# A change to a kernel

A Trainium2 kernel in raw Bass. Each change is traced through the code before it is run; then its result is given, and at the end why.

## The inputs

From the reference program:

~~~python
D_MODEL = 1024
BATCH = 1
SEQ = 512
DEPTH = 1
D_CONV = D_MODEL
CONV_K = 3
HEAD_DIM = 64
N_HEADS = D_MODEL // HEAD_DIM
N_KV_HEADS = 4
GROUP = N_HEADS // N_KV_HEADS
D_ATTN = N_HEADS * HEAD_DIM
D_KV = N_KV_HEADS * HEAD_DIM
WINDOW = 128
BLOCK = 128
ROPE_THETA = 10000.0
D_FF = 2816
N_MOD = 9
EPS = 1e-6
ADA_INIT = 0.5
NEG_INF = -1e30
IN_SPLITS = [D_CONV, D_CONV, D_CONV, D_ATTN, D_KV, D_KV, D_MODEL, D_MODEL]
IN_OFFSETS = [int(o) for o in np.cumsum(IN_SPLITS)[:-1]]
D_IN = int(sum(IN_SPLITS))
MIX_WIDTH = D_MODEL
NSA_WIDTH = MIX_WIDTH // 2
NSA_HEAD_DIM = 64
NSA_HEADS = NSA_WIDTH // NSA_HEAD_DIM
NSA_KV_HEADS = 2
NSA_GROUP = NSA_HEADS // NSA_KV_HEADS
NSA_KV_WIDTH = NSA_KV_HEADS * NSA_HEAD_DIM
CMP_STRIDE = 16
CMP_BLOCK = 2 * CMP_STRIDE
CMP_HIDDEN = 4 * NSA_HEAD_DIM
SEL_BLOCK = 64
N_SELECT = 16
WINDOW_2 = 512
Q_BLOCK = 128
FORCED_SCORE = 1.0e4
MLSTM_WIDTH = MIX_WIDTH - NSA_WIDTH
MLSTM_HEADS = 4
MLSTM_V_DIM = MLSTM_WIDTH // MLSTM_HEADS
def setup_inputs(seed=0):
    out = dict(first_inputs(seed))
    for name, value in second_inputs(seed + 1).items():
        if name != "x":
            out[name + "_2"] = value
    return out
def setup_inputs(seed=0):
    import zlib
    import numpy as np
    out = dict(_drawn_inputs(seed))
    spreads = {}
    factors = {'g_ffn1': 4.738,
     'sinks': 8.0,
     'g_ffn2': 4.909,
     'cmp_pos_k_2': 52.788,
     'cmp_pos_v_2': 7.582,
     'conv_b_2': 6.631,
     'mlstm_norm_2': 3.897,
     'mix_norm_post_2': 3.607,
     'xattn_norm_pre_2': 4.443,
     'mem_norm_2': 2.742,
     'xattn_norm_post_2': 13.285,
     'ffn_norm_pre_2': 11.202,
     'ffn_norm_post_2': 22.535}
    for name, (base, spread) in spreads.items():
        noise = np.random.default_rng([zlib.crc32(name.encode()), seed]).standard_normal(out[name].shape)
        drawn = base * np.exp(spread * noise) if base else spread * noise
        out[name] = __import__('jax').numpy.asarray(drawn.astype(out[name].dtype))
    for name, factor in factors.items():
        out[name] = (out[name] * factor).astype(out[name].dtype)
    return out
~~~

## The kernel

This version passes the check below. Parts that the changes do not touch are left out, as marked.

~~~python
from contextlib import ExitStack
import numpy as np
import concourse.bass as bass
from concourse import mybir
F32 = mybir.dt.float32
F32R = mybir.dt.float32r
ALU = mybir.AluOpType
ACT = mybir.ActivationFunctionType
AX = mybir.AxisListType.X
P = 128
S = 512
D = 1024
DT = D // P
NT = S // P
FF = 2816
FT = FF // P
MEM = 256
HD = 64
# ... lines 19 to 27 left out
AT, NB = {}, 0
for _name, _n in SECTIONS:
    AT[_name] = NB
# ... lines 31 to 33 left out
ADA_BLOCKS = 9 * DT // 2
ADA_FIRST = 8
# ... lines 36 to 41 left out
def used(b):
    return b + START + 1 - (4 if not isinstance(b, int) else sum(c <= b for c in CMP))
# ... lines 44 to 51 left out
CONSTS = (("ident", 128), ("rot", 128), ("swap", 128), ("tri", 512), ("cos", 512), ("sin", 512),
# ... lines 53 to 57 left out
NDIST = S + P
class Joined:
    def __init__(self, first, second):
        self.first, self.second = first, second
    def __getitem__(self, at):
        rows, t, cut = at
        return (self.first if t < NT else self.second)[rows, t, cut]
class Steps:
    def __init__(self, sem, names):
        self.sem, self.names, self.given = sem, names, 0
        assert len(set(names)) == len(names)
    def one(self, name):
        assert self.names[self.given] == name, (name, self.names[self.given])
        self.given += 1
        return 1
    def at(self, name):
        return self.names.index(name) + 1
def build(nc, ten):
    ctx = ExitStack()
    with ctx:
        def sem(name):
            return ctx.enter_context(nc.semaphore(name))
        def alloc(stack, name, shape, dt=F32):
            return stack.enter_context(nc.sbuf_tensor(name, shape, dt))
# ... lines 82 to 87 stand in the diff
        halfnorm = sb("halfnorm", [P, 4])
        c_act = sb("c_act", [P, DT])
# ... lines 90 to 94 left out
        with ExitStack() as s:
            t_hi3 = alloc(s, "t_hi3", [P, 3, 4, 256], F32R)
        x = sb("x", [P, DT, S])
        with ExitStack() as s:
            ada_slots = [alloc(s, f"ada_slot{b}", [P, 2, D]) for b in range(4)]
        with ExitStack() as s:
            tail_gain, tail_sq = alloc(s, "tail_gain", [P, DT, S]), alloc(s, "tail_sq", [P, 4, S])
        with ExitStack() as s:
# ... lines 103 to 109 left out
        with ExitStack() as s:
# ... lines 111 to 114 left out
        with ExitStack() as s:
# ... lines 116 to 119 left out
        with ExitStack() as s:
# ... lines 121 to 124 left out
        with ExitStack() as s:
            alloc(s, "consts_hole", [P, KAT["tri"]])
            s_lo31 = alloc(s, "s_lo31", [P, 3, 4, P], F32R)
# ... lines 128 to 133 stand in the diff
        ps = ctx.enter_context(nc.psum_tensor("ps", [P, 8, S], F32))
        nmx = [sb(f"nmx{k}", [P, 2]) for k in range(3)]
# ... lines 136 to 138 left out
        with ExitStack() as s:
# ... lines 140 to 143 left out
        with ExitStack() as s:
            hid_hi, hid_lo = alloc(s, "hid_hi", [P, 8, S], F32R), alloc(s, "hid_lo", [P, 8, S], F32R)
            y = alloc(s, "y", [P, DT, S])
            with ExitStack() as t:
# ... lines 148 to 151 left out
            with ExitStack() as t:
# ... lines 153 to 162 left out
            with ExitStack() as t:
# ... lines 164 to 171 left out
                with ExitStack() as r:
                    pt1 = [alloc(r, f"pt1_{k}", [P, 2, 256]) for k in range(2)]
                    sc1 = [alloc(r, f"sc1_{k}", [P, 2, 272]) for k in range(3)]
# ... lines 175 to 199 left out
        with ExitStack() as s:
# ... lines 201 to 219 left out
            mo = alloc(s, "mo", [P, 4, S])
            with ExitStack() as t:
                pt2 = [alloc(t, f"pt2_{k}", [P, 2, S]) for k in range(2)]
# ... lines 223 to 227 left out
                sc2 = [normed_pair, act32, square_pair]
# ... lines 229 to 237 left out
        with ExitStack() as s:
# ... lines 239 to 245 left out
            with ExitStack() as t:
                sc3 = [*(alloc(t, f"sc3_{k}", [P, 2, 256]) for k in range(2)), normed2[0]]
                pt3 = [alloc(t, "pt3", [P, 2, 256]), normed2[1]]
        ada_slots += ada_raw
        assert len(ada_slots) == ADA_FIRST
        scratch = nc.dram_tensor("bias_rows", (8, P, NDIST), F32, kind="Internal").ap()
        def col(name, i=0, n=1):
            return cols[:, CAT[name] + i:CAT[name] + i + n]
        def const(name, n=None):
            width = dict(CONSTS)[name] if n is None else n
# ... lines 256 to 269 left out
        block_done, block_used = sem("block_done"), sem("block_used")
# ... lines 271 to 296 left out
        scores_ready, biased, sink_set = sem("scores_ready"), sem("biased"), sem("sink_set")
        exp_done, probs_ready, turned = sem("exp_done"), sem("probs_ready"), sem("turned")
        pt_ready, pv_done = sem("pt_ready"), sem("pv_done")
        out_hi, out_lo = sem("out_hi"), sem("out_lo")
# ... lines 301 to 309 left out
        ca = Steps(sem("cmp_act"), ["gsig", "gT", "kvs", "hi0", "hi1", "hidden0", "mq", "hidden1",
# ... lines 311 to 332 left out
        items = [("local", j, n, 0) for j in range(8) for n in range(NT)]
        L1 = len(items)
        items += [("sparse", j, n, br) for j in range(4) for n in range(NT) for br in range(3)]
        L2 = len(items)
        items += [("cross", h, pair, 0) for h in range(4) for pair in range(2)]
        L3 = len(items)
        def nkeys(g):
            ph, j, n, br = items[g]
            if ph == "local":
                return 128 if n == 0 else 256
            if ph == "sparse":
# ... lines 344 to 358 stand in the diff
                return [(j, sums_bank(g))] if n == NT - 1 else []
            if ph == "sparse":
                return [(j, sums_bank(g))] if (n, br) == (NT - 1, 2) else []
            return [(2 * j + e, sums_bank(g) + e) for e in range(2)] if n == 1 else []
        outs_before = [sum(len(out_tiles(i)) for i in range(g)) for g in range(L3 + 1)]
        def fill_half(r):
            return r // 8, (r // 4) % 2, r % 4
        def fill_parts(g):
            ph, j, n, br = items[g]
            if ph == "local":
                return [g]
            r = 8 * j + 2 * n + br + 1
            return [r] if br and r < 32 else []
        def first_parts(g0):
            return range(2) if items[g0][0] == "sparse" else range(0)
        def hid_base(ffn, third):
            return ffn * FT + 8 * third + (8 if ffn else 0)
# ... lines 376 to 386 stand in the diff
        def nth(b):
            return SEVEN.index(b)
        def quad(k, row, column):
            bank = (2 * k, 2 * k + 1, 4 + 2 * k, 5 + 2 * k)[row]
            return ps[:, bank, HALF * column:HALF * column + HALF]
        def quad_row(k, row):
            bank = (2 * k, 2 * k + 1, 4 + 2 * k, 5 + 2 * k)[row]
            return ps[:, bank, :].rearrange("p (a n) -> p a n", a=2)
# ... lines 395 to 420 left out
        def _(sp):
# ... lines 422 to 462 left out
            late = (ADA_BLOCKS - ADA_FIRST) // 2
# ... lines 464 to 490 left out
        def _(pe):
# ... lines 492 to 515 left out
            def seven_products(p, k, idx, offset):
# ... lines 517 to 519 left out
                early, late = token_half(0), token_half(1)
                gate, up = slice(0, P), slice(P, 2 * P)
                w, s2, ahi, alo = (w_hi[k], w_lo[k]), (s_hi[k], s_lo[k]), act_hi, act_lo
                def product(out, left, right):
                    for t in range(4):
                        lh, ll = left(0, t), left(1, t)
                        rh, rl = right(0, t), right(1, t)
                        mm(out, lh, rh, t == 0, False)
                        mm(out, lh, rl, False, False)
                        last = mm(out, ll, rh, False, t == 3)
                    return last
# ... lines 531 to 548 left out
                product(quad(k, 0, 1), weight(0, up), tokens(0, late)).then_inc(block_done, 1)
            def last_block(b, hi, lo, tiles=DT, offset=0, begin=None):
                k = b % 2
                pe.wait_ge(split_lo, b + 1)
                pe.wait_ge(block_used, used(b) - START)
# ... lines 554 to 697 left out
            def token_tail(b, tiles):
# ... lines 699 to 723 left out
                for k in range(2):
                    pe.wait_ge(split_lo, b + k + 1)
                    pe.wait_ge(block_used, used(b + k) - START)
# ... lines 727 to 747 left out
            def ffn(idx, b0, act_base, offset=0, begin=None, paired=False, tail=False):
# ... lines 749 to 752 left out
                for third, n in enumerate(THIRDS):
                    s = (b0 + 12 * third) // 2
                    for first, end in gu_loops(n, ada):
# ... lines 756 to 770 left out
                        if g is not None:
# ... lines 772 to 784 left out
                            last_block(2 * s + 3, hid_hi, hid_lo, tiles=n, begin=begin)
                    g = next(groups, None)
# ... lines 787 to 793 stand in the diff
                    if c == 0 and u == 0:
                        pe.wait_ge(split_lo, b + 1)
                        if m:
                            pe.wait_ge(block_used, used(b - 1))
                    if c == 0 and u == 1:
                        pe.wait_ge(half_used, halves[0])
                    if AT["mv"] <= b < AT["mv"] + 2:
# ... lines 801 to 824 stand in the diff
                    for a in range(2):
                        out = scores_of(g, a)
                        half = slice(64 * a, 64 * a + 64)
                        cut = slice(n * P, n * P + P)
                        if ph == "local":
                            k0 = P * (n - 1) if n else 0
                            last = mm3(out, hid_hi[half, j, cut], hid_lo[half, j, cut],
                                       k1_hi[half, j // 4, k0:k0 + nk], k1_lo[half, j // 4, k0:k0 + nk])
                        elif ph == "sparse" and br == 0:
                            mm(out, nq_hi[half, j, cut].bitcast(F32), kcmp[half, 0:nk], True, False)
                            last = mm(out, nq_lo[half, j, cut].bitcast(F32), kcmp[half, 0:nk], False,
                                      True)
                        elif ph == "sparse":
                            last = mm3(out, nq_hi[half, j, cut], nq_lo[half, j, cut],
                                       kk_hi[half, br - 1, 0:nk], kk_lo[half, br - 1, 0:nk])
                        else:
                            i = 2 * n + a
                            cut = slice(i * P, i * P + P)
                            for e in range(2):
                                t = 2 * j + e
                                last = mm3(out, qx_hi[:, t, cut], qx_lo[:, t, cut], mn_hi[:, t, :],
                                           mn_lo[:, t, :], e == 0, e == 1)
# ... lines 847 to 854 stand in the diff
                                                       sc(g)[:, a, k:k + w], ident)
                    last.then_inc(turned, 1)
                def product(g):
                    ph, j, n, br = items[g]
                    pe.wait_ge(pt_ready, g + 1)
                    if ph == "cross":
                        if n == 0 and j >= 2:
                            pe.wait_ge(out_lo, outs_before[g] - 2)
                        for a in range(2):
                            m = (2 * n + a) * P
                            for e in range(2):
                                for i in range(2):
                                    f = j * 256 + e * P
                                    last = mm(ps[:, sums_bank(g) + e, m:m + P], vx[:, i, f:f + P],
                                              pt(g)[:, a, i * P:i * P + P], i == 0, i == 1)
                        last.then_inc(pv_done, 1)
# ... lines 871 to 878 stand in the diff
                            out = ps[64 * a:64 * a + 64, sums_bank(g), n * P:n * P + P]
                            if ph == "local":
                                f = (j // 4) * P + 64 * a
                                v = v1[:, (n - 1 if n else 0) + i, f:f + 64]
                                start, stop = i == 0, i == len(tiles) - 1
                            elif br == 0:
                                v = vcmp[0:w, 64 * a:64 * a + 64]
                                start, stop = True, False
                            else:
                                f = (br - 1) * P + 64 * a
                                v = vv[:, i, f:f + 64]
                                start, stop = False, br == 2 and i == len(tiles) - 1
# ... lines 891 to 918 stand in the diff
            for k in range(START):
# ... lines 920 to 923 left out
            for pair in range(4):
# ... lines 925 to 927 left out
                for first, end in ((0, S), (S, NDIST)):
                    for u in range(2):
                        rows = slice(64 * u, 64 * u + 33)
                        last = mm(ps[:, k + 2 * u + first // S, 0:end - first],
                                  relb[rows, 2 * pair + u, :], selector[rows, first:end])
# ... lines 933 to 974 left out
            pe.wait_ge(out_lo, outs_before[L1])
# ... lines 976 to 986 left out
            pe.wait_ge(block_used, used(AT["misc"]) - START)
# ... lines 988 to 992 left out
            def shift_forget():
                pe.wait_ge(block_used, used(AT["misc"]))
                mm(ps[0:P - FROW, 6, :], ident[:, FROW:P], irow[:]).then_inc(mp.sem, mp.one("shift"))
            block_tm(AT["vv"] // 2, 0, act_hi, act_lo, between=shift_forget)
            wait(ca, "gsig")
# ... lines 998 to 1001 left out
            pe.wait_ge(block_used, used(AT["kvc"]))
# ... lines 1003 to 1024 left out
            wait(ca, "kvs")
# ... lines 1026 to 1028 left out
            def query_piece(first, end):
                b = AT["nqb"]
                if first == 0:
                    pe.wait_ge(split_lo, b + 1)
                    pe.wait_ge(block_used, used(AT["mq"]))
# ... lines 1034 to 1043 left out
            wait(ca, "hidden1")
            wait(ca, "gT")
# ... lines 1046 to 1051 left out
            wait(ca, "hiddenT")
# ... lines 1053 to 1065 left out
            pe.wait_ge(block_used, used(AT["mk"]))
            def score(c):
                h, kb, e = mlstm_item(c)
                half = slice(64 * e, 64 * e + 64)
                mm(ps[:, SCORE_BANKS[c % 4], 0:S - kb * P], mqk[half, 2 + h // 2, kb * P:kb * P + P],
                   mqk[half, h // 2, kb * P:S]).then_inc(mp.sem, mp.one(f"scores{c}"))
            def maximum(h, bank):
                row = slice(32 * h, 32 * h + 1)
                mm(ps[:, bank, :], ones[row, :], frow[row, :]).then_inc(mp.sem, mp.one(f"max{h}"))
# ... lines 1075 to 1078 left out
            def mlstm_begin(i):
                if i == 0:
                    wait(md, "run")
                    pe.wait_ge(block_used, used(AT["mv"] + 1))
                    maximum(0, 7)
                if i == 1:
                    pe.wait_ge(biased, L2 - 1)
# ... lines 1086 to 1091 left out
            pe.wait_ge(pt_ready, L2)
            score(2)
            score(3)
            pe.wait_ge(out_lo, outs_before[L2])
# ... lines 1096 to 1125 left out
            def piece(b, first, end):
                k = b % 2
                if first == 0:
                    pe.wait_ge(split_lo, b + 1)
                    pe.wait_ge(block_used, used(b) - START)
# ... lines 1131 to 1202 left out
        def _(act):
            norms = [0]
            count = {"normed": 0, "half": 0}
            def fn(out, in_, func=ACT.Copy, **kw):
                return nc.scalar.activation(out, in_, func, **kw)
# ... lines 1208 to 1235 left out
            def take_root(blocks=NT):
                act.wait_ge(ms_ready, norms[0])
                fn(root[:, 0:blocks], ps[:, 4, 0:blocks], ACT.Sqrt, bias=eps[:, 0:1],
                   scale=1.0 / D).then_inc(root_ready, 1)
            def prenorm(shift=None, first=0, end=DT, after=None, full=None):
                for t in range(first, end):
# ... lines 1242 to 1248 left out
                    else:
                        fn(act_hi[:, t, :], gained[t % 4], ACT.Identity,
                           bias=shift[:, t:t + 1]).then_inc(act32_ready, 1)
            def prenorm_full(shift):
                def keep(t):
                    fn(act_full[:, t, :], gained[t % 4], ACT.Identity,
                       bias=shift[:, t:t + 1]).then_inc(full_ready, 1)
                for t in range(DT):
                    act.wait_ge(normed_ready, count["normed"] + 1)
                    count["normed"] += 1
                    fn(act_hi[:, t, :], gained[t % 4], ACT.Identity,
                       bias=shift[:, t:t + 1]).then_inc(act32_ready, 1)
# ... lines 1261 to 1263 left out
            def ffn_seven(idx, b0, source):
                t_hi, t_raw, t1_raw = t_high_of[idx], t_raw_of[idx], t1_raw_of[idx]
                s_hi, turn = s_high_of[idx], int(idx == 2)
# ... lines 1267 to 1293 left out
                for third, n in enumerate(THIRDS):
                    b = b0 + 12 * third
                    for j in range(n):
# ... lines 1297 to 1303 left out
                        act.wait_ge(block_used, used(b))
# ... lines 1305 to 1321 left out
            def gained_squares(t, source, name="g_final", use=0):
                scale = col(name, t)
                if t == 0:
                    fn(gsum[:], source, ACT.Square, scale=scale).then_inc(gsq_ready, 1)
                elif t < DT - 2:
                    if t >= 3:
                        act.wait_ge(gsum_step, 5 * use + t - 2)
                    fn(gsquare[t % 2][:], source, ACT.Square, scale=scale).then_inc(gsq_ready, 1)
            def token_tail(b0, tiles):
                def gain_y(m, h=None):
                    cut = slice(0, S) if h is None else token_half(h)
                    fn(tail_gain[:, m, cut], y[:, m, cut],
                       scale=col("fpost", m)).then_inc(tail_gained, 1)
# ... lines 1335 to 1338 left out
                def half_root(h):
                    act.wait_ge(ms_ready, norms[0] + h)
                    fn(root[:, 2 * h:2 * h + 2], ps[:, 4, 2 * h:2 * h + 2], ACT.Sqrt, bias=eps[:, 0:1],
                       scale=1.0 / D).then_inc(root_ready, 1)
                act.wait_ge(block_used, used(b0))
# ... lines 1344 to 1352 left out
                act.wait_ge(block_used, used(b0 + 1))
# ... lines 1354 to 1375 left out
            def ffn(b0, source, gained=False, second_split=False, tail=False):
                for third, n in enumerate(THIRDS):
# ... lines 1378 to 1394 left out
                    elif tail:
# ... lines 1396 to 1398 left out
            def residual_squares(b0, source, gained=False, prepared=False):
                for q in range(4):
# ... lines 1401 to 1407 left out
                    act.wait_ge(block_used, used(b))
                    for t in (2 * q, 2 * q + 1):
                        if t != 6:
                            squares(t, source[:, t, :])
                        if gained is True:
                            gained_squares(t, source[:, t, :])
# ... lines 1414 to 1433 stand in the diff
                    target = {"local": hid_hi, "sparse": nq_hi, "cross": act_hi}[items[g][0]]
                    for t, bank in out_tiles(g):
                        act.wait_ge(pv_done, g + 1)
                        fn(target[:, t, :], ps[:, bank, :]).then_inc(out_hi, 1)
                def hi_quarter(r):
                    m, quarter = divmod(r, 8)
                    if quarter < 4:
                        p, k = divmod(fill + m + 1, 2)
                        if quarter == 0:
                            act.wait_ge(raw_in[k], 16 * (p + 1))
                            act.wait_ge(block_done, 2 * p + k + 1)
                        cut = slice(2 * quarter, 2 * quarter + 2)
                        last = fn(w_hi[k][:, cut, :], raw[k][:, cut, :])
# ... lines 1447 to 1468 stand in the diff
            act.wait_ge(cols_in, 16)
            fn(c_act[:], col("c", 0, DT), ACT.Silu).then_inc(c_ready, 1)
            def bias_rows(pair):
                act.wait_ge(brow_sum, pair + 1)
                for u in range(2):
                    k = 4 * (pair % 2) + 2 * u
                    fn(biasrow[2 * pair + u][:], ps[:, k:k + 2, :].rearrange("p a n -> p (a n)")[:, 0:NDIST],
                       scale=-1.0).then_inc(brow_copied, 1)
# ... lines 1477 to 1522 left out
            for r in range(5):
# ... lines 1524 to 1526 left out
                if r == 0:
                    act.wait_ge(block_used, used(b - 1))
                if r >= 2:
                    act.wait_ge(rot_sum, r - 1)
                fn(unrot[b % 2][:], ps[:, 2 * (b % 2):2 * (b % 2) + 2, :],
                   scale=-HD ** -0.5 if r < 4 else 1.0).then_inc(unrot_ready, 1)
# ... lines 1533 to 1539 left out
            act.wait_ge(block_used, used(AT["attnproj"] - 1))
# ... lines 1541 to 1554 left out
            fn(root[:], twosum[:], ACT.Sqrt, scale=1.0 / D).then_inc(root_ready, 1)
# ... lines 1556 to 1559 left out
            act.wait_ge(block_used, used(AT["misc"]))
            fn(gsig[:], irow[:], ACT.Sigmoid).then_inc(ca.sem, ca.one("gsig"))
# ... lines 1562 to 1564 left out
            fn(square[0], square[1], ACT.Ln, bias=ones[:, 0:1]).then_inc(ma.sem, ma.one("ln"))
            hi_next(AT["kk"])
            wait(cp, "gateT")
            fn(gT[:], ps[:, 6, :].rearrange("p (i n) -> p i n", n=P)).then_inc(ca.sem, ca.one("gT"))
            wait(cp, "swap")
            fn(kvs[:], ps[:, 4:6, :]).then_inc(ca.sem, ca.one("kvs"))
# ... lines 1571 to 1578 left out
            fn(cb_hi[0][:], cb[:]).then_inc(ca.sem, ca.one("hi0"))
            act.wait_ge(block_done, done(AT["nqa"]))
            fn(nq_hi[:, 0:2, :], ps[:, 0:2, :], scale=-HD ** -0.5).then_inc(qk_hi, 1)
            hi_next(AT["mq"])
            wait(cd, "cb1")
            fn(cb_hi[1][:], cb[:]).then_inc(ca.sem, ca.one("hi1"))
            def hidden(e):
                act.wait_ge(block_done, done(CMP[2 * e + 1]))
                fn(hc[0:62, e, :], ps[0:62, 4 + e, 0:256], ACT.Silu) \
                    .then_inc(ca.sem, ca.one(f"hidden{e}"))
            def convolved(e, name):
                wait(cd, f"conv{e}")
                for u in range(2):
                    last = fn(mqk[:, 2 * e + u, :], usum[:, u, :], ACT.Silu,
                              bias=col("conv2b", 2 * e + u))
                last.then_inc(ca.sem, ca.one(name))
# ... lines 1595 to 1604 left out
            rows = scratch.rearrange("h p n -> h (p n)")[:, P - 1:P - 1 + P * (NDIST - 1)]
# ... lines 1606 to 1608 left out
            fn(hcT.rearrange("p e i n -> p (e i) n"),
               ps[:, 6, 0:256].rearrange("p (a n) -> p a n", n=64)[:, :, 0:62]) \
                .then_inc(ca.sem, ca.one("hiddenT"))
            convolved(1, "mk")
            act.wait_ge(block_done, done(AT["nqb"]))
            fn(nq_hi[:, 2:4, :], ps[:, 2:4, :], scale=-HD ** -0.5).then_inc(qk_hi, 1)
            def negated(h, bank):
                wait(mp, f"max{h}")
                fn(nmax[h][:], ps[:, bank, :], scale=-1.0).then_inc(ma.sem, ma.one(f"nmax{h}"))
# ... lines 1618 to 1632 left out
            def mlstm_begin(i):
# ... lines 1634 to 1636 left out
                if i == 1:
                    negated(1, 7)
                    act.wait_ge(biased, L2)
# ... lines 1640 to 1677 left out
            act.wait_ge(block_used, used(AT["out2"]))
            squares(0, y[:, 0, :])
            squares(1, y[:, 1, :])
            for q in (1, 2):
                hi_next(AT["out2"] + q + 1)
                act.wait_ge(block_used, used(AT["out2"] + q))
# ... lines 1684 to 1773 left out
        def _(dve):
# ... lines 1775 to 2097 left out
            def ffn_seven(idx, b0, gate):
# ... lines 2099 to 2101 left out
                turn, sums = int(idx == 2), 4 * idx - 4
# ... lines 2103 to 2136 left out
                def add_products(b):
# ... lines 2138 to 2140 left out
                    early, late = gu[k][:, :, token_half(0)], gu[k][:, :, token_half(1)]
# ... lines 2142 to 2149 left out
                def activation_sums():
                    early, late = token_half(0), token_half(1)
# ... lines 2152 to 2165 left out
                def product(b):
                    k = b % 2
                    count["silu"] += 1
                    dve.wait_ge(silu_ready, count["silu"])
                    up = gu[k][:, 0, :] if b in SEVEN else ps[:, 2 * k + 1, :]
                    v.tensor_tensor(gu[k][:, 0, :], gu[k][:, 1, :], up, ALU.mult).then_inc(block_used, 1)
# ... lines 2172 to 2181 left out
                for third, n in enumerate(THIRDS):
                    b = b0 + 12 * third
                    for j in range(n):
# ... lines 2185 to 2188 left out
                        if (third, j) == (0, 3):
                            dve.wait_ge(t_high, sums + 4)
                            late = token_half(1)
                            v.tensor_tensor(act_lo[:, 0:4, late], t1_raw[:],
                                            act_hi[:, 0:4, late].bitcast(F32), ALU.subtract).then_inc(t_low, 1)
# ... lines 2194 to 2196 left out
                        if (third, j) == (0, turn):
# ... lines 2198 to 2211 left out
                    elif idx == 2:
# ... lines 2213 to 2215 left out
            def attention(g0, g1, fill=None, take_half=None, ahead=None):
                def bias(g):
# ... lines 2218 to 2225 stand in the diff
                            add = const("mask")[:, 256 - nk:256]
                            least = negsink[:, 2 * j + a:2 * j + a + 1]
                        elif ph == "sparse":
                            first = P * (NT - 1 - n)
                            row = table[:, j + 4 * a, :]
                            add = row[:, first + 31:S:16] if br == 0 else row[:, first:S]
                        else:
                            add = zeros[:, 0:nk]
                        last = v.tensor_tensor_reduce(sc(g)[:, a, 0:nk],
                                                      scores_of(g, a), add, 1.0, least,
                                                      ALU.add, ALU.min, nmx[g % 3][:, a:a + 1])
                    last.then_inc(biased, 1)
                def norm(g):
                    ph, j, n, br = items[g]
                    dve.wait_ge(exp_done, g + 1)
                    w = inv[g % 3]
                    link(v.reciprocal(w[:], den[g % 3][:]))
                    if ph == "sparse" and n == 0 and br == 0:
                        link(v.tensor_scalar(w[:], w[:], const("valid"), None, ALU.mult))
                    nk = nkeys(g)
                    for a in range(2):
                        gate = None
                        if ph == "sparse":
                            at = 1 + 3 * j + br + 12 * a
                            gate = gT[:, n, at:at + 1]
                        last = v.tensor_scalar(sc(g)[:, a, 0:nk], sc(g)[:, a, 0:nk], w[:, a:a + 1],
                                               gate, ALU.mult, *([ALU.mult] if gate is not None else []))
                    last.then_inc(probs_ready, 1)
                def outs(g):
                    hi_to, lo_to = {"local": (hid_hi, hid_lo), "sparse": (nq_hi, nq_lo),
                                    "cross": (act_hi, act_lo)}[items[g][0]]
                    for i, (t, bank) in enumerate(out_tiles(g)):
                        dve.wait_ge(out_hi, outs_before[g] + i + 1)
                        v.tensor_tensor(lo_to[:, t, :], ps[:, bank, :], hi_to[:, t, :].bitcast(F32),
                                        ALU.subtract).then_inc(out_lo, 1)
                def fill_step(r):
                    m, u, c = fill_half(r)
                    if u == 1 and c < 2:
                        p, k = divmod(fill + m + 1, 2)
                        if c == 0:
                            dve.wait_ge(split_hi, 2 * p + k + 1)
                        cut = slice(4 * c, 4 * c + 4)
                        last = v.tensor_tensor(w_lo[k][:, cut, :], raw[k][:, cut, :],
                                               w_hi[k][:, cut, :].bitcast(F32), ALU.subtract)
                        if c == 1:
                            last.then_inc(split_lo, 1)
                    if c == 3:
                        if u == 0:
                            count["half"] += 1
                            dve.wait_ge(half_done, count["half"])
                            take_half(2 * m).then_inc(half_used, 1)
# ... lines 2277 to 2299 stand in the diff
            v.memset(eps[:], EPS).then_inc(filled, 1)
            dve.wait_ge(filled, 1)
# ... lines 2302 to 2304 left out
            for h in range(8):
                rows = slice(64 * (h % 2), 64 * (h % 2) + 33)
                last = v.tensor_scalar(relb[rows, h, :], ones[rows, :], rel[rows, h:h + 1], None,
# ... lines 2308 to 2345 left out
            for i in range(4):
                for u in range(2):
# ... lines 2348 to 2352 left out
                    dve.wait_ge(block_used, used(b))
# ... lines 2354 to 2365 left out
                dve.wait_ge(block_used, used(b))
# ... lines 2367 to 2394 left out
            for r in range(5):
# ... lines 2396 to 2407 left out
                dve.wait_ge(block_used, used(b))
# ... lines 2409 to 2423 left out
            for q in range(4):
# ... lines 2425 to 2431 left out
                dve.wait_ge(block_used, used(b))
# ... lines 2433 to 2496 left out
            wait(ca, "gsig")
# ... lines 2498 to 2508 left out
            def blocks_of(e):
                if e == 0:
                    wait(ca, "kvs")
# ... lines 2512 to 2804 left out
    rows, n = w.shape
# ... lines 2806 to 2811 left out
        blocks.append(np.concatenate([tiles(w) for w in parts], axis=2))
# ... lines 2813 to 2816 left out
        first = 0
# ... lines 2818 to 2830 left out
    rows = heads_to_rows(local_head, 16)
# ... lines 2832 to 2840 left out
    nq, kc, vc, ks, vs, kw, vw, gt, mq, mk, mv, mi, mf, mo = cut(
        a["w_in_2"][0], [512] + [128] * 6 + [24, 256, 256, 512, 4, 4, 512])
# ... lines 2843 to 2850 left out
    rows = heads_to_rows(sparse_head, 8)
# ... lines 2852 to 2870 left out
        part = np.asarray(vec).reshape(-1, P).T
# ... lines 2872 to 2945 left out
~~~

## The check

Each version is built for the chip and then run in the instruction-level simulator with its race detector on. The run must end, and the outputs must be finite and agree with the reference within bounds. A version can fail by a data race, a semaphore race, a deadlock, NaN or inf, wrong values, a read of memory that it has not written, or a refusal by the build. The simulator fills memory that was never written with NaN and refuses most reads of bytes that still belong to an earlier tile.

## Change 1, to the kernel above

~~~diff
--- before.py
+++ after.py
@@ -82,6 +82,8 @@
         def sb(name, shape, dt=F32):
             return alloc(ctx, name, shape, dt)
         cols = sb("cols", [P, NCOL])
+        with ExitStack() as s:
+            sc0 = [alloc(s, "sc0_0", [P, 2, 32])]
         mods = sb("mods", [P, 72])
         gains = sb("gains", [P, 5, DT])
         negsink = sb("negsink", [P, 16])
@@ -128,6 +130,9 @@
         consts = sb("consts", [P, NCONST])
         zeros = sb("zeros", [P, 256])
         ones = sb("ones", [P, P])
+        with ExitStack() as s:
+            pt0 = alloc(s, "pt0", [P, 2, P])
+            sc0.append(alloc(s, "sc0_1", [P, 2, 32]))
         w2 = sb("w2", [P, 2, 2, HD])
         quarter_sum = sb("quarter_sum", [P, 32])
         ada_part = [sb(f"ada_part{k}", [P, 32]) for k in range(2)]
@@ -344,15 +349,21 @@
                 return 8 * n + 7 if br == 0 else 128 * (n + 1)
             return MEM
         def sc(g):
-            return {"local": sc1, "sparse": sc2, "cross": sc3}[items[g][0]][g % 3]
+            ph, j, n, br = items[g]
+            if ph == "sparse":
+                return sc2[(2 * (NT * j + n) + br - 1) % 3] if br else sc0[n % 2]
+            return {"local": sc1, "cross": sc3}[ph][g % 3]
         def pt(g):
-            return {"local": pt1, "sparse": pt2, "cross": pt3}[items[g][0]][g % 2]
+            ph, j, n, br = items[g]
+            if ph == "sparse":
+                return pt2[br - 1] if br else pt0
+            return {"local": pt1, "cross": pt3}[ph][g % 2]
         def key_tiles(g):
             n = nkeys(g)
             return [(k, min(128, n - k)) for k in range(0, n, 128)]
         def sums_bank(g):
             ph, j, n, br = items[g]
-            return 6 if j % 2 == 0 or ph == "sparse" else {"local": 5, "cross": 2}[ph]
+            return 2 if ph == "cross" and j % 2 else 6
         def out_tiles(g):
             ph, j, n, br = items[g]
             if ph == "local":
@@ -376,11 +387,18 @@
         def scores_of(g, a):
             if items[g][0] == "cross":
                 return ps[:, g % 2, 256 * a:256 * a + MEM]
+            if items[g][0] == "sparse":
+                return ps[:, (4, 0, 2)[items[g][3]] + a, 0:nkeys(g)]
             return ps[:, 2 * (g % 2) + a, 0:nkeys(g)]
+        TURNED = ((0, P, 2 * P), (0, 2 * P, 0), (3 * P, 0, 0), (0, 0, 0))
+        TURNS_AFTER = ((), ((2, 0),), ((2, 1),), ((1, 0), (2, 1)))
         def turned_to(g, rows, width):
-            if items[g][0] == "sparse":
-                return ps[0:rows, 4:6, 0:width]
-            return ps[0:rows, 4, :].rearrange("p (a n) -> p a n", a=2)[:, :, 0:width]
+            ph, j, n, br = items[g]
+            if ph == "sparse":
+                first = TURNED[n][br]
+                return ps[0:rows, 4:6, first:first + width]
+            bank = 4 + g % 2 if items[g][0] == "local" else 4
+            return ps[0:rows, bank, :].rearrange("p (a n) -> p a n", a=2)[:, :, 0:width]
         HALF = S // 2
         SEVEN = [AT[name] + 12 * third + j for name in ("ffn2", "ffn3") for third, n in enumerate(THIRDS)
                  for j in range(4 if third == 0 else 0, n)]
@@ -787,7 +805,7 @@
                     if g is not None:
                         ada_folded_columns(g)
             def attention(g0, g1, fill=None, behind=None, ahead=None):
-                def part(r):
+                def part(r, sides=(0, 1)):
                     m, u, c = fill_half(r)
                     b = fill + m
                     k = b % 2
@@ -801,24 +819,25 @@
                         i = 2 * u + c // 2
                         cut = slice(i * P, i * P + P)
                         out = ps[:, 7, 256 * (c // 2):256 * (c // 2) + 256]
-                        for t in range(4 * (c % 2), 4 * (c % 2) + 4):
+                        for t in [4 * (c % 2) + 2 * e + f for e in sides for f in range(2)]:
                             mm(out, act_hi[:, t, cut], w_hi[k][:, t, :], t == 0, False)
                             mm(out, act_lo[:, t, cut], w_hi[k][:, t, :], False, False)
                             last = mm(out, act_hi[:, t, cut], w_lo[k][:, t, :], False, t == DT - 1)
                     else:
                         cut = slice(u * P, u * P + P)
                         out = ps[:, 7, :]
-                        for t in (2 * c, 2 * c + 1):
+                        for t in [2 * c + e for e in sides]:
                             mm(out, w_hi[k][:, t, cut], act_hi[:, t, :], t == 0, False)
                             mm(out, w_hi[k][:, t, cut], act_lo[:, t, :], False, False)
                             last = mm(out, w_lo[k][:, t, cut], act_hi[:, t, :], False, t == DT - 1)
-                    if c == 3:
+                    if c == 3 and 1 in sides:
                         last.then_inc(block_done if u else half_done, 1)
                         halves[0] += 1 - u
                 def scores(g):
                     ph, j, n, br = items[g]
-                    if g - g0 >= 2:
-                        pe.wait_ge(biased, g - 1)
+                    back = 3 if ph == "sparse" else 2
+                    if g - g0 >= back:
+                        pe.wait_ge(biased, g - back + 1)
                     nk = nkeys(g)
                     if ph == "cross" and n == 0:
                         pe.wait_ge(block_used, used(AT["xq"] + j))
@@ -847,8 +866,16 @@
                     last.then_inc(scores_ready, 1)
                 def turn(g):
                     pe.wait_ge(probs_ready, g + 1)
-                    if g > g0:
-                        pe.wait_ge(pt_ready, g)
+                    ph, j, n, br = items[g]
+                    before = {"local": 2, "sparse": 3, "cross": 1}[ph]
+                    if g - g0 >= before:
+                        pe.wait_ge(pt_ready, g - before + 1)
+                    if ph == "sparse":
+                        if br == 0 and g + 3 < g1:
+                            pe.wait_ge(biased, g + 4)
+                        for later, earlier in TURNS_AFTER[n]:
+                            if br == later:
+                                pe.wait_ge(pt_ready, g - later + earlier + 1)
                     for a in range(2):
                         for k, w in key_tiles(g):
                             last = nc.tensor.transpose(turned_to(g, w, k + P)[:, a, k:],
@@ -871,8 +898,8 @@
                         return
                     if n == 0 and br == 0 and ph == "sparse":
                         pe.wait_ge(out_lo, outs_before[g])
-                    elif n == 0 and br == 0 and j >= 2:
-                        pe.wait_ge(out_lo, outs_before[g] - 1)
+                    elif n == 0 and br == 0 and j >= 1:
+                        pe.wait_ge(out_lo, outs_before[g])
                     tiles = key_tiles(g)
                     for i, (k, w) in enumerate(tiles):
                         for a in range(2):
@@ -891,28 +918,64 @@
                             last = mm(out, v, pt(g)[0:w, a, k:k + P], start, stop)
                     last.then_inc(pv_done, 1)
                 scores(g0)
-                for r in first_parts(g0):
-                    part(r)
-                if items[g0][0] == "sparse":
-                    pe.wait_ge(block_used, used(AT["nqb"]))
                 if items[g0][0] == "local":
                     pe.wait_ge(block_used, used(AT["v"]))
+                    scores(g0 + 1)
+                    for g in range(g0, g1, 2):
+                        if g + 2 < g1:
+                            scores(g + 2)
+                            scores(g + 3)
+                        part(g)
+                        turn(g)
+                        turn(g + 1)
+                        part(g + 1)
+                        product(g)
+                        product(g + 1)
+                    return
+                if items[g0][0] == "sparse":
+                    scores(g0 + 1)
+                    for r in first_parts(g0):
+                        part(r)
+                    pe.wait_ge(block_used, used(AT["nqb"]))
+                    scores(g0 + 2)
+                    def fill_side(g, sides):
+                        for r in fill_parts(g):
+                            part(r, sides)
+                    for a in range(g0, g1, 3):
+                        b, c, n = a + 1, a + 2, items[a][2]
+                        if a + 3 < g1:
+                            scores(a + 3)
+                            scores(b + 3)
+                            scores(c + 3)
+                        fill_side(b, (0, 1))
+                        turn(a)
+                        if a + 3 == g1:
+                            ahead(0)
+                        if n == NT - 1:
+                            fill_side(c, (0,))
+                        turn(b)
+                        if a + 3 == g1:
+                            ahead(1)
+                        if n in (1, 2):
+                            fill_side(c, (0,))
+                        if n == NT - 1:
+                            fill_side(c, (1,))
+                        turn(c)
+                        if n == 0:
+                            fill_side(c, (0,))
+                        if n < NT - 1:
+                            fill_side(c, (1,))
+                        for g in (a, b, c):
+                            product(g)
+                    return
                 scores(g0 + 1)
                 scores(g0 + 2)
                 for g in range(g0, g1):
                     if g + 3 < g1:
                         scores(g + 3)
-                    parts = fill_parts(g) if fill is not None else []
-                    for r in parts:
-                        part(r)
-                    if parts:
-                        turn(g)
                     if g > g0:
                         product(g - 1)
-                    if not parts:
-                        turn(g)
-                    if ahead is not None and g >= g1 - 3:
-                        ahead(g - g1 + 3)
+                    turn(g)
                     if behind is not None and g >= g1 - 2:
                         behind(g - g1 + 2, 0, 4)
                 product(g1 - 1)
@@ -1414,20 +1477,22 @@
                         elif gained:
                             gained_squares(t, source[:, t, :], gained, 1)
             def attention(g0, g1, fill=None, ahead=None):
-                def exps(g):
+                def exps(g, heads=(0, 1)):
                     act.wait_ge(biased, g + 1)
                     nk = nkeys(g)
                     if items[g][0] == "local":
                         act.wait_ge(sink_set, g + 1)
                         nk += 1
-                    for a in range(2):
+                    for a in heads:
                         last = fn(sc(g)[:, a, 0:nk], sc(g)[:, a, 0:nk], ACT.Exp, scale=-1.0,
                                   bias=nmx[g % 3][:, a:a + 1], accum_out=den[g % 3][:, a:a + 1])
-                    last.then_inc(exp_done, 1)
+                    if 1 in heads:
+                        last.then_inc(exp_done, 1)
                 def copy(g):
                     act.wait_ge(turned, g + 1)
-                    if g - g0 >= 2:
-                        act.wait_ge(pv_done, g - 1)
+                    back = 3 if items[g][0] == "sparse" else 2
+                    if g - g0 >= back:
+                        act.wait_ge(pv_done, g - back + 1)
                     rows, width = min(nkeys(g), P), P * len(key_tiles(g))
                     fn(pt(g)[0:rows, :, 0:width], turned_to(g, rows, width)).then_inc(pt_ready, 1)
                 def outs(g):
@@ -1447,22 +1512,60 @@
                         if quarter == 3:
                             last.then_inc(split_hi, 1)
                 exps(g0)
-                for r in first_parts(g0):
-                    hi_quarter(r)
+                if items[g0][0] == "local":
+                    exps(g0 + 1)
+                    for g in range(g0, g1, 2):
+                        if g > g0:
+                            outs(g - 1)
+                        hi_quarter(g)
+                        hi_quarter(g + 1)
+                        if g + 2 < g1:
+                            exps(g + 2)
+                        copy(g)
+                        copy(g + 1)
+                        if g + 2 < g1:
+                            exps(g + 3)
+                    outs(g1 - 1)
+                    return
+                if items[g0][0] == "sparse":
+                    exps(g0 + 1)
+                    for r in first_parts(g0):
+                        hi_quarter(r)
+                    exps(g0 + 2)
+                    for a in range(g0, g1, 3):
+                        b, c, following = a + 1, a + 2, a + 3 < g1
+                        for r in fill_parts(b):
+                            hi_quarter(r)
+                        if following:
+                            exps(a + 3)
+                            exps(b + 3)
+                        copy(a)
+                        if not following:
+                            ahead(0)
+                        copy(b)
+                        if not following:
+                            ahead(1)
+                        apart = following and items[a][2] == NT - 1
+                        if apart:
+                            exps(c + 3, (0,))
+                        copy(c)
+                        if following:
+                            exps(c + 3, (1,) if apart else (0, 1))
+                        else:
+                            ahead(2)
+                        for r in fill_parts(c):
+                            hi_quarter(r)
+                        outs(c)
+                        if items[a] == ("sparse", 2, 3, 0):
+                            act.wait_ge(block_used, used(AT["mo"] + 1))
+                            fn(mo[:], mo[:], ACT.Tanh, scale=0.5).then_inc(ca.sem, ca.one("mo"))
+                    return
                 for g in range(g0, g1):
                     if g + 1 < g1:
                         exps(g + 1)
                     copy(g)
                     if g > g0:
                         outs(g - 1)
-                    if fill is not None:
-                        for r in fill_parts(g):
-                            hi_quarter(r)
-                    if items[g] == ("sparse", 2, 3, 0):
-                        act.wait_ge(block_used, used(AT["mo"] + 1))
-                        fn(mo[:], mo[:], ACT.Tanh, scale=0.5).then_inc(ca.sem, ca.one("mo"))
-                    if ahead is not None and g >= g1 - 3:
-                        ahead(g - g1 + 3)
                 outs(g1 - 1)
             act.dma_start(cols[:], ten["cols"]).then_inc(cols_in, 16)
             act.dma_start(selector[0:33, :], ten["selector"]).then_inc(sel_in, 16)
@@ -2218,8 +2321,9 @@
                     ph, j, n, br = items[g]
                     nk = nkeys(g)
                     dve.wait_ge(scores_ready, g + 1)
-                    if g - g0 >= 3:
-                        dve.wait_ge(turned, g - 2)
+                    back = (6, 5, 4)[br] if ph == "sparse" else 3
+                    if g - g0 >= back:
+                        dve.wait_ge(turned, g - back + 1)
                     for a in range(2):
                         least = 3e38
                         if ph == "local":
@@ -2277,23 +2381,57 @@
                         else:
                             dve.wait_ge(block_done, done(fill + m))
                             take_half(2 * m + 1).then_inc(block_used, 1)
-                late = 1 if items[g0][0] == "sparse" else 2
                 bias(g0)
                 bias(g0 + 1)
                 norm(g0)
+                if items[g0][0] == "sparse":
+                    bias(g0 + 2)
+                    norm(g0 + 1)
+                    for a in range(g0, g1, 3):
+                        b, c, following = a + 1, a + 2, a + 3 < g1
+                        if following:
+                            bias(a + 3)
+                        norm(c)
+                        if a > g0:
+                            outs(a - 1)
+                        if following:
+                            bias(b + 3)
+                            norm(a + 3)
+                            norm(b + 3)
+                        for r in fill_parts(b):
+                            fill_step(r)
+                        if following:
+                            bias(c + 3)
+                        for r in fill_parts(c):
+                            fill_step(r)
+                    ahead(1)
+                    ahead(2)
+                    outs(g1 - 1)
+                    return
+                if items[g0][0] == "local":
+                    norm(g0 + 1)
+                    for g in range(g0, g1, 2):
+                        if g + 2 < g1:
+                            bias(g + 2)
+                        if g > g0:
+                            outs(g - 1)
+                        fill_step(g)
+                        if g + 2 < g1:
+                            bias(g + 3)
+                            norm(g + 2)
+                        fill_step(g + 1)
+                        if g + 2 < g1:
+                            norm(g + 3)
+                    outs(g1 - 1)
+                    return
                 for g in range(g0, g1):
                     if g + 2 < g1:
                         bias(g + 2)
                     if g + 1 < g1:
                         norm(g + 1)
-                    if g >= g0 + late:
-                        outs(g - late)
-                    if fill is not None:
-                        for r in fill_parts(g):
-                            fill_step(r)
-                    if ahead is not None and g >= g1 - 2:
-                        ahead(g - g1 + 3)
-                for g in range(g1 - late, g1):
+                    if g >= g0 + 2:
+                        outs(g - 2)
+                for g in range(g1 - 2, g1):
                     outs(g)
             v.memset(ones[:], 1.0)
             v.memset(zeros[:], 0.0)
~~~

### Trace

1. Hunks in order.
 - Allocation: `sc0_0` [P,2,32] in a closed stack before `mods`; `pt0` [P,2,P] and `sc0_1` in a closed stack before `w2`.
 - `sc`, `pt`, `sums_bank`: sparse items get `sc0[n % 2]` or three rotating `sc2` buffers, and `pt0` or `pt2[br-1]`; local sums always use bank 6.
 - `scores_of`, `turned_to`: sparse scores in banks 4-5, 0-1, 2-3 by `br`; turned tiles in columns `TURNED[n][br]` of banks 4-5; local turned tiles in bank `4 + g % 2`.
 - PE: `part` takes `sides`; waits in `scores`, `turn`, `product` change; separate local, sparse and cross loops.
 - ACT: `exps` takes heads; `copy` goes back three; new loops.
 - DVE: `bias` goes back 6, 5, 4; new loops.

2. Does the overlay destroy live bytes? `sc0_0` is 256 B under `mods` (288 B). `pt0` is 1024 B, exactly under `w2` (2*2*64*4). `sc0_1` (256 B) lies under `quarter_sum` (128 B) and `ada_part0` (128 B). `mods` has 72 columns, which matches nine modulations of the first layer. `w2` has the shape of the compression's second weight, which the reads after `hiddenT` should finish before sparse attention. Their readers are left out; nothing printed reads them later. PE's earlier reads precede `turn(32)`, whose `turned` increment releases the copy into `pt0`.

3. Are the `sc` distances right? Items start at g0=32, G=4j+n, g=32+3G+br. For br=1, q=2G; q-3 is br 2 of G-2, five items back, and `bias` waits `turned, g-4`. For br=2, q-3 is br 1 of G-1, four back. `sc0` repeats after six, also across j because NT is even. All three match (6, 5, 4).

4. `nmx` and `den` still rotate by three, nearer than those waits. Can `bias(35)` overwrite `nmx` before `exps(32)` reads it? DVE runs `norm(32)` first, which waits `exp_done, 33`. `bias(36)` follows `norm(33)`; `bias(37)` follows `norm(34)`. `exps(35)` overwrites `den` only after `biased` 36, and `bias(35)` is behind `norm(32)`. The order holds in every trip, and also for the early head `exps(c + 3, (0,))`, whose bias is behind `norm(c)`.

5. Bytes of banks 4-5. n=0: columns 0-128, 128-256, 256-384, disjoint. n=1: 0-128, 256-512, then 0-256, with (2,0) waiting for the first copy. n=2: 384-512, 0-384, 0-384, with (2,1). n=3: 0-128, 0-512, 0-512, with (1,0) and (2,1). The next br-0 scores sit at columns 0 to at most 31; `turn(a)` waits `biased, g + 4`, so `bias(a+3)` has read them. `scores(a+3)` is issued after the previous three products, each having waited its `pt_ready`, so the old turned tiles are out.

6. Same bank, different columns: at n=0, `turn(33)` writes columns 128-256 of banks 4-5 with no wait for `copy(32)`, which reads 0-128. The Trainium skill's PSUM page says two engines on one bank and quadrant collide whatever the columns. If the check enforces bank granularity, this is a conflict. The passing code has a similar form: `half_root(h)` reads `ps[:, 4, 2*h:2*h+2]` after `ms_ready, norms[0] + h`, so two column pieces of bank 4 are handed over one by one; the PE lines between are left out. The suspicion stays open as the chief risk; byte overlap there is none.

7. First sparse trip. PE: scores 32 and 33, parts 0 and 1, scores 34, then 35 (`biased` 33), 36 (34), 37 (35), all given by the DVE prologue. `turn(32)` needs `biased` 36; DVE's `bias(35)` has no back wait (3<6). `bias(37)` needs `turned` 34, given by `turn(33)`. `turn(33)` needs `norm(33)`, from the prologue. `norm(35)` and `norm(36)` need ACT's exps 35 and 36, placed before `copy(32)`. `part(3)` follows `turn(34)`, which needs `norm(34)`, ahead of `fill_step(3)`. No cycle.

8. Middle trip n=3, j=0: items 41-43, parts 8 and 9. `hi_quarter(8)` needs block 0 finished by part 7, in the trip before. `part(8)` needs `block_used` from `fill_step(7)`, also before. `bias(44)` waits `turned` 41. `exps(46, (0,))` comes before `copy(43)`; of the turns, `bias(46)` needs only those through `turn(42)`. At j=1, `product(44)` waits `out_lo` for item 43: ACT's `outs(43)` waits `pv_done` 44, already issued, and DVE's `outs(a - 1)` precedes nothing PE still owes. Splitting `part` by `sides` keeps t ascending and increments only with side 1; no other work uses bank 7 between.

9. Last trip a=77. DVE has `bias(79)` from the trip before, so `biased` is complete. PE: `turn(77)`, `ahead(0)`, `turn(78)` (needs `pt_ready` 78; ACT copies 77 before its own `ahead(0)`), `ahead(1)`, `turn(79)`, products. `mlstm_begin(1)` waits `biased` 79; item 78 is br 1 in banks 0-1 and item 79 in 2-3, as under the old parity. PE no longer calls `ahead(2)`; printed branches are i==0 and i==1 only, lines 1086-1091 being left out. ACT and DVE keep their `ahead(2)`.

10. Copies: three pt buffers, and `copy` waits `pv_done, g-2`, so `product(g-3)` is done. `pt0` receives 7 to 31 rows and 128 columns; products read `0:w` of them. Sparse sums in bank 6 start on br 0 and run a, b, c together, so no foreign start clears an open group.

11. Local: `scores(2)` waits `biased` 1, `scores(3)` 2. `bias(3)` needs `turned` 1, and `turn(0)` follows only parts already split. Bank 5 is new for turned tiles; odd items wait `pt_ready, g-1`. All sums in bank 6: `product(4)` waits `out_lo` 1, with `outs(3)` after `bias(6)`, whose scores are issued first. `fill_step(3)` needs `part(3)`, after `turn(3)`, whose `norm(3)` closed the trip before. `hi_quarter(8)` needs `part(7)`, after `turn(7)`; no cycle. Cross keeps product before turn, banks 2 and 6, and late = 2.

12. First sparse scores moved to banks 4-5 before the `nqb` wait. The earlier `hidden1` read of bank 5 is closed by `wait(ca, "hidden1")`; users in lines 1046-1065 are left out. Items 33 and 34 take banks 0-1 before and 2-3 after that wait, matching `mk` and `nqb`.

13. Weighing: every byte reuse closes on a printed wait or queue order, and no cycle was found. The riskiest access is `turn(33)` beside `copy(32)` in banks 4-5; bytes are kept apart by `TURNED[0]`, the bank is not. The forecast is a pass, with a bank conflict as the main alternative.

Verdict before the run: it passes the check (chance of passing: 64 in 100).

### Result

The version failed with a data race.

~~~text
PsumBankConflict: PSUM bank conflict (core 0): Activation READ(ps) and the earlier PE WRITE(ps) both use PSUM bank 4, partitions 0-31, and nothing orders them: the earlier instruction is PE instruction #6867 and engine Activation is only synchronized with PE instructions through #6864.
Prior Instruction I-5159 :  PE Matmult wait:S[probs_ready]>=35 out=[dt.float32@ps_set+2304:[[4096, 128], [1, 128]]] in=[dt.float32@consts_set:[[2305, 128], [1, 128]], dt.float32@act32_set:[[1024, 128], [1, 128]]] start_tensor_calc=True stop_tensor_calc=True is_transpose=True tile_size=(128, 128) tile_position=(0, 0) 
Current Instruction I-10312 : ACT Activation wait:S[turned]>=33 out=[dt.float32@pt0_set:[[256, 7], [1, 256]]] in=[dt.float32@ps_set+2048:[[4096, 7], [512, 2], [1, 128]], 0, 1, 0] func=ActivationFunctionType.Copy  update:S[pt_ready]++1
~~~

## Trying a fix

Step 6 found this bank conflict. The message shows it for `copy(32)`: wait `turned`>=33, reading bank 4 columns 0-127. PE #6867 is `turn(34)`: wait `probs_ready`>=35, offset 2304, column 256. `"sparse": 3` drops the needed `pt_ready` wait; banks 4-5 require distance 1.

~~~diff
--- before.py
+++ after.py
@@ -868,5 +868,5 @@
                     pe.wait_ge(probs_ready, g + 1)
                     ph, j, n, br = items[g]
-                    before = {"local": 2, "sparse": 3, "cross": 1}[ph]
+                    before = {"local": 2, "sparse": 1, "cross": 1}[ph]
                     if g - g0 >= before:
                         pe.wait_ge(pt_ready, g - before + 1)
~~~

Each sparse `turn(g)` now waits for `copy(g - 1)`, so ACT has left banks 4-5 first. `copy(a)` needs only `exps(b + 3)`, whose `bias(b + 3)` needs the previous trip's turn; `copy(b)` precedes the early `exps(c + 3, (0,))`. No cycle results. Remaining risk lies in later sparse trips, the overlays' left-out readers and PE's dropped `ahead(2)`. A pass is likely. Chance of passing: 77 in 100.

The patched version passed the check.

The run confirms the cure, in the simulator and not on a chip: each sparse `turn(g)` now follows `copy(g - 1)`. That gives up the overlap of a turn with the preceding copy and makes the `TURNS_AFTER` waits redundant; they could go.

"banks 4-5 require distance 1" is too strong: they need an order, and this is one. "`copy(a)` needs only `exps(b + 3)`" is false: it also waits on `turned` and `pv_done` and stands behind `hi_quarter`; none of these needs `turn(b)`, so there is still no cycle. For the overlays' readers and PE's dropped `ahead(2)` only the run speaks, because the deciding lines are left out.

## Why change 1 failed

Nothing ordered `turn(34)`'s write to bank 4 and `copy(32)`'s read of it, and both touch partitions 0-31. The deciding rule is bank and 32-partition quadrant, from the Trainium skill's PSUM page. Before the change, `if g > g0: pe.wait_ge(pt_ready, g)` kept it. The same gap stood at n=1 (both later turns) and n=2 (`turn(b)`).

A chip can be harmed when the two overlap in time: that page measured TensorE writes against ScalarE reads at disjoint columns, with the collision error, and colliding readers mostly got wrong data.

The trace in hindsight. Step 6 found the mechanism and cited the right rule, then left it open: "If the check enforces bank granularity, this is a conflict." The check as printed names no such condition, but the cited page says the hardware collides on bank and quadrant whatever the columns, so the step had its answer. The comparison with `half_root` rested on an order of PE that is not printed and should have weighed nothing.

Step 6 named only `turn(33)`; `turn(34)` was equally unordered.

Step 5 counts the columns rightly but asks only about bytes. With `TURNS_AFTER = ((), ((2, 0),), ((2, 1),), ...)` and `act.wait_ge(turned, g + 1)`, the printed code already showed unordered pairs in banks 4-5 in the trips n=0, n=1 and n=2. The patched version closes them all with one distance.

Step 13 ranked the conflict as an alternative although it is a missing order, visible to a checker that follows order. Its "every byte reuse closes on a printed wait or queue order" also claims too much: steps 2 and 12 had left readers and users in lines that are not printed.

Step 8 miscounts one wait: item 44 has br 0, so with a back of six `bias(44)` waits `turned` 39; 41 is the wait of `bias(45)`. The true wait is for an earlier turn, so the slip hides no cycle.

To carry over. When a change packs several tiles of one PSUM bank into different columns and loosens a wait between two engines that access them, demand an order per bank and 32-partition quadrant; disjoint columns close nothing.
